# A change to a kernel

A Trainium2 kernel in Tile. Each change is traced through the code before it is run; then its result is given, and at the end why.

## The reference

~~~python
import math
import jax, jax.numpy as jnp
from jax import lax
import numpy as np
D_MODEL = 1024
BATCH = 1
SEQ = 1024
DEPTH = 1
BRANCH_WIDTH = D_MODEL
N_BRANCHES = 3
CHUNK = 128
GMLP_GROUPS = 8
GMLP_GROUP_DIM = BRANCH_WIDTH // GMLP_GROUPS
CONV_WIDTH = 31
XATTN_HEADS = 4
XATTN_HEAD_DIM = BRANCH_WIDTH // XATTN_HEADS
MEM_LEN = 256
OFF_A_U = 0
OFF_A_V = OFF_A_U + BRANCH_WIDTH
OFF_A_G = OFF_A_V + BRANCH_WIDTH
OFF_B_A = OFF_A_G + BRANCH_WIDTH
OFF_B_B = OFF_B_A + BRANCH_WIDTH
OFF_B_G = OFF_B_B + BRANCH_WIDTH
OFF_C_Q = OFF_B_G + BRANCH_WIDTH
OFF_C_G = OFF_C_Q + BRANCH_WIDTH
OFF_MERGE = OFF_C_G + BRANCH_WIDTH
N_IN = OFF_MERGE + N_BRANCHES * D_MODEL
RMS_EPS = 1e-6
LN_EPS = 1e-5
kernel_name = "hybrid_gmlp_conformer_xattn_gated_merge"
def rms_norm(x, g):
    xf = x.astype(jnp.float32)
    y = xf * lax.rsqrt(jnp.mean(xf * xf, axis=-1, keepdims=True) + RMS_EPS)
    return (y * g.astype(jnp.float32)).astype(x.dtype)
def layer_norm(x, g, b):
    xf = x.astype(jnp.float32)
    mu = jnp.mean(xf, axis=-1, keepdims=True)
    xc = xf - mu
    var = jnp.mean(xc * xc, axis=-1, keepdims=True)
    y = xc * lax.rsqrt(var + LN_EPS)
    return (y * g.astype(jnp.float32) + b.astype(jnp.float32)).astype(x.dtype)
def gmlp_spatial_gate(u, v, w_s, b_s):
    bsz, seq, width = v.shape
    n_chunks = seq // CHUNK
    mask = jnp.tril(jnp.ones((CHUNK, CHUNK), dtype=bool))
    ws = jnp.where(mask[None], w_s, 0.0).astype(v.dtype)
    vr = v.reshape(bsz, n_chunks, CHUNK, GMLP_GROUPS, GMLP_GROUP_DIM)
    sv = jnp.einsum('gts,bcsgd->bctgd', ws, vr) + b_s.T.astype(v.dtype)[None, None, :, :, None]
    return u * sv.reshape(bsz, seq, width)
def causal_depthwise_conv(x, w, b):
    k = w.astype(x.dtype)[:, None, :]
    y = lax.conv_general_dilated(
        x, k, window_strides=(1,), padding=[(CONV_WIDTH - 1, 0)],
        dimension_numbers=('NWC', 'WIO', 'NWC'), feature_group_count=x.shape[-1])
    return y + b.astype(x.dtype)
def memory_cross_attention(q, mem_n, w_kv):
    bsz, seq, _ = q.shape
    kv = jnp.einsum('bmd,de->bme', mem_n, w_kv).reshape(bsz, MEM_LEN, 2, XATTN_HEADS, XATTN_HEAD_DIM)
    k, v = kv[:, :, 0], kv[:, :, 1]
    qh = q.reshape(bsz, seq, XATTN_HEADS, XATTN_HEAD_DIM)
    scores = jnp.einsum('bshd,bmhd->bhsm', qh.astype(jnp.float32), k.astype(jnp.float32))
    probs = jax.nn.softmax(scores * (1.0 / math.sqrt(XATTN_HEAD_DIM)), axis=-1).astype(v.dtype)
    out = jnp.einsum('bhsm,bmhd->bshd', probs, v)
    return out.reshape(bsz, seq, BRANCH_WIDTH)
def setup_inputs(seed: int = 0) -> dict:
    key = jax.random.key(seed)
    ks = jax.random.split(key, 20)
    f32 = jnp.float32
    nrm = lambda k, shape, scale: jax.random.normal(k, shape, f32) * scale
    return {
        "x": nrm(ks[0], (BATCH, SEQ, D_MODEL), 1.0),
        "mem": nrm(ks[1], (BATCH, MEM_LEN, D_MODEL), 1.0),
        "norm_g": 1.0 + nrm(ks[2], (DEPTH, D_MODEL), 0.02),
        "mem_norm_g": 1.0 + nrm(ks[3], (DEPTH, D_MODEL), 0.02),
        "w_in": nrm(ks[4], (DEPTH, D_MODEL, N_IN), D_MODEL ** -0.5),
        "gmlp_ln_g": 1.0 + nrm(ks[5], (DEPTH, BRANCH_WIDTH), 0.02),
        "gmlp_ln_b": nrm(ks[6], (DEPTH, BRANCH_WIDTH), 0.02),
        "w_s": nrm(ks[7], (DEPTH, GMLP_GROUPS, CHUNK, CHUNK), CHUNK ** -0.5),
        "b_s": 1.0 + nrm(ks[8], (DEPTH, GMLP_GROUPS, CHUNK), 0.02),
        "conv_w": nrm(ks[9], (DEPTH, CONV_WIDTH, BRANCH_WIDTH), CONV_WIDTH ** -0.5),
        "conv_b": nrm(ks[10], (DEPTH, BRANCH_WIDTH), 0.02),
        "conv_ln_g": 1.0 + nrm(ks[11], (DEPTH, BRANCH_WIDTH), 0.02),
        "conv_ln_b": nrm(ks[12], (DEPTH, BRANCH_WIDTH), 0.02),
        "w_kv": nrm(ks[13], (DEPTH, D_MODEL, 2 * BRANCH_WIDTH), D_MODEL ** -0.5),
        "w_branch": nrm(ks[14], (DEPTH, N_BRANCHES, BRANCH_WIDTH, D_MODEL), BRANCH_WIDTH ** -0.5),
        "w_out": nrm(ks[15], (DEPTH, D_MODEL, D_MODEL), D_MODEL ** -0.5),
        "final_norm_g": 1.0 + nrm(ks[16], (D_MODEL,), 0.02),
    }
def reference(x, mem, norm_g, mem_norm_g, w_in, gmlp_ln_g, gmlp_ln_b, w_s, b_s,
              conv_w, conv_b, conv_ln_g, conv_ln_b, w_kv, w_branch, w_out, final_norm_g):
    W = BRANCH_WIDTH
    for l in range(DEPTH):
        h = rms_norm(x, norm_g[l])
        z = jnp.einsum('bsd,de->bse', h, w_in[l])
        u = jax.nn.gelu(z[..., OFF_A_U:OFF_A_U + W])
        v = layer_norm(jax.nn.gelu(z[..., OFF_A_V:OFF_A_V + W]), gmlp_ln_g[l], gmlp_ln_b[l])
        br_a = gmlp_spatial_gate(u, v, w_s[l], b_s[l]) * jax.nn.silu(z[..., OFF_A_G:OFF_A_G + W])
        glu = z[..., OFF_B_A:OFF_B_A + W] * jax.nn.sigmoid(z[..., OFF_B_B:OFF_B_B + W])
        c = causal_depthwise_conv(glu, conv_w[l], conv_b[l])
        c = jax.nn.silu(layer_norm(c, conv_ln_g[l], conv_ln_b[l]))
        br_b = c * jax.nn.silu(z[..., OFF_B_G:OFF_B_G + W])
        mem_n = rms_norm(mem, mem_norm_g[l])
        att = memory_cross_attention(z[..., OFF_C_Q:OFF_C_Q + W], mem_n, w_kv[l])
        br_c = att * jax.nn.silu(z[..., OFF_C_G:OFF_C_G + W])
        branches = jnp.stack([br_a, br_b, br_c], axis=2)
        proj = jnp.einsum('bsnw,nwd->bsnd', branches, w_branch[l])
        gates = jax.nn.sigmoid(z[..., OFF_MERGE:OFF_MERGE + N_BRANCHES * D_MODEL]).reshape(
            x.shape[0], x.shape[1], N_BRANCHES, D_MODEL)
        merged = jnp.einsum('bsnd,bsnd->bsd', gates, proj)
        x = x + jnp.einsum('bsd,de->bse', merged, w_out[l])
    return rms_norm(x, final_norm_g)
_first_inputs = setup_inputs
def setup_inputs(seed=0):
    import zlib
    import numpy as np
    out = dict(_first_inputs(seed))
    spreads = {}
    factors = {'norm_g': 5.557,
     'mem_norm_g': 8.0,
     'gmlp_ln_g': 8.0,
     'gmlp_ln_b': 8.0,
     'b_s': 8.0,
     'conv_b': 8.0,
     'conv_ln_g': 8.0,
     'conv_ln_b': 8.0,
     'final_norm_g': 2.86}
    for name, (base, spread) in spreads.items():
        noise = np.random.default_rng([zlib.crc32(name.encode()), seed]).standard_normal(out[name].shape)
        drawn = base * np.exp(spread * noise) if base else spread * noise
        out[name] = __import__('jax').numpy.asarray(drawn.astype(out[name].dtype))
    for name, factor in factors.items():
        out[name] = (out[name] * factor).astype(out[name].dtype)
    return out
_narrow_inputs = setup_inputs
def setup_inputs(seed=0):
    out = dict(_narrow_inputs(seed))
    wider = {'gmlp_ln_g': 5.64,
     'gmlp_ln_b': 5.6,
     'b_s': 4.4,
     'conv_b': 9.62,
     'conv_ln_g': 12.0,
     'conv_ln_b': 12.0,
     'final_norm_g': 3.23}
    for name, times in wider.items():
        mean = out[name].mean()
        out[name] = (mean + times * (out[name] - mean)).astype(out[name].dtype)
    return out
_drawn_inputs = setup_inputs
def setup_inputs(seed=0):
    import zlib
    import numpy as np
    out = dict(_drawn_inputs(seed))
    spreads = {}
    factors = {}
    for name, (base, spread) in spreads.items():
        noise = np.random.default_rng([zlib.crc32(name.encode()), seed]).standard_normal(out[name].shape)
        drawn = base * np.exp(spread * noise) if base else spread * noise
        out[name] = __import__('jax').numpy.asarray(drawn.astype(out[name].dtype))
    for name, factor in factors.items():
        out[name] = (out[name] * factor).astype(out[name].dtype)
    return out
~~~

## The kernel

This version passes the check below. Parts that the changes do not touch are left out, as marked.

~~~python
from contextlib import ExitStack
import concourse.bass as bass
import concourse.tile as tile
from concourse import mybir
from concourse.masks import make_identity
from concourse._compat import with_exitstack
F32 = mybir.dt.float32
F32R = mybir.dt.float32r
AF = mybir.ActivationFunctionType
ALU = mybir.AluOpType
AX = mybir.AxisListType
PSUM = bass.MemoryType.PSUM
DRAM = bass.MemoryType.DRAM
P = 128
D = 1024
S = 1024
KT = D // P
TT = S // P
H = 512
M = 256
MT = M // P
HEADS = 4
HD = 256
TAPS = 31
PAD = TAPS - 1
RMS_EPS = 1e-6
LN_EPS = 1e-5
BLK_U, BLK_V, BLK_GA, BLK_BA, BLK_BB, BLK_GB, BLK_Q, BLK_GC, BLK_M0 = range(9)
(COL_NORM, COL_MEMN, COL_CLG, COL_CLB, COL_CB, COL_LNG, COL_LNB) = range(0, 56, 8)
COL_CW = 56
NCOL = COL_CW + KT * TAPS
@with_exitstack
def trunk(ctx, tc, xt, x, memt, wf, wv, wkf, wkv, wbr, wb1, wo, wst, bs, cols, fng, out):
    nc = tc.nc
    V, A, G, T = nc.vector, nc.scalar, nc.gpsimd, nc.tensor
    const = ctx.enter_context(tc.tile_pool(name="const", bufs=1))
    wpool = ctx.enter_context(tc.tile_pool(name="wpool", bufs=2))
    slots = ctx.enter_context(tc.tile_pool(name="slots", bufs=NSLOT))
    small = ctx.enter_context(tc.tile_pool(name="small", bufs=2))
    dram = ctx.enter_context(tc.tile_pool(name="dram", bufs=1, space=DRAM))
    ps1 = ExitStack()
    bank1 = ps1.enter_context(tc.tile_pool(name="bank1", bufs=8, space=PSUM))
    uid = [0]
    def nm(s):
        uid[0] += 1
        return f"{s}_{uid[0]}"
    def slot(dt=F32, shape=(P, 1024), s="s"):
        return slots.tile(list(shape), dt, tag="slot", name=nm(s))
    def op(shape=(P, 2, H), s="op"):
        return wpool.tile(list(shape), F32R, tag="op", name=nm(s), bufs=NOP)
    def half(s="u"):
        return wpool.tile([P, H], F32, tag="half", name=nm(s), bufs=NHALF)
    def bank(s="b"):
        return bank1.tile([P, H], F32, tag="b", name=nm(s))
    def f(ap):
        return ap.bitcast(F32)
    def split(src, hi, lo):
        A.copy(hi, src)
        V.tensor_tensor(lo, src, f(hi), ALU.subtract)
    def keep(ins):
        tc.keep_in_program_order(ins)
    def raw_load(src, pin=False):
        raw = wpool.tile([P, 1024], F32, tag="raw", name=nm("raw"), bufs=NRAW)
        ins = nc.sync.dma_start(out=raw, in_=src)
        if pin:
            keep(ins)
        return raw
    def wchunk(src, raw=None):
        hi, lo = op((P, 1024), "whi"), op((P, 1024), "wlo")
        split(raw_load(src) if raw is None else raw, hi, lo)
        return hi, lo
    def flat(ps):
        return ps.rearrange("p a b -> p (a b)")
    def rsqrt(a, w):
        s = small.tile([P, w], F32, tag=f"rs_s{w}", name=nm("rs_s"))
        y = small.tile([P, w], F32, tag=f"rs_y{w}", name=nm("rs_y"))
        t = small.tile([P, w], F32, tag=f"rs_t{w}", name=nm("rs_t"))
        A.activation(out=s, in_=a, func=AF.Sqrt)
        V.reciprocal(out=y, in_=s)
        V.tensor_tensor(t, y, y, ALU.mult)
        V.tensor_tensor(t, t, a, ALU.mult)
        V.tensor_scalar(t, t, -0.5, 1.5, ALU.mult, ALU.add)
        V.tensor_tensor(y, y, t, ALU.mult)
        return y
    def mean_rsqrt(ssum, n, eps, ps):
        for i in range(n):
            T.matmul(ps[:, i:i + 1], ssum[:, i * P:(i + 1) * P], ones[:, 0:1], start=True, stop=True)
        a = small.tile([P, n], F32, tag=f"ms{n}", name=nm("ms"))
        V.tensor_scalar(a, ps[:, :n], 1.0 / D, eps, ALU.mult, ALU.add)
        return rsqrt(a, n)
    def spread(r, n, dst, mk):
        for i0 in range(0, n, 4):
            w = min(4, n - i0)
            ps = mk()
            for i in range(w):
                dg = small.tile([P, P], F32, tag="dg", name=nm("dg"), bufs=4)
                V.tensor_scalar(dg, ident, r[:, i0 + i:i0 + i + 1], None, ALU.mult)
                T.matmul(ps[:, i * P:(i + 1) * P], ones, dg, start=True, stop=True)
            A.copy(dst[:, i0 * P:(i0 + w) * P], ps[:, :w * P])
    def sumsq(src, acc_tile, first, w):
        if first:
            A.activation(out=acc_tile, in_=src, func=AF.Square)
        else:
            sq = slot(shape=(P, w), s="sq")
            A.activation(out=sq, in_=src, func=AF.Square)
            V.tensor_tensor(acc_tile, acc_tile, sq, ALU.add)
    def store(dst, src):
        G.dma_start(out=dst, in_=src)
    def load(src, dt=F32, shape=(P, 1024), s="ld", eng=None):
        t = slot(dt, shape, s)
        (eng or (nc.sync if dt == F32 else G)).dma_start(out=t, in_=src)
        return t
    def spill(s, dt=F32, shape=(P, S)):
        return dram.tile(list(shape), dt, name=nm(s))
    ones = const.tile([P, P], F32, name="ones")
    G.memset(ones, 1.0)
    onesd = const.tile([P, P], F32, name="onesd")
    G.memset(onesd, 1.0 / D)
    ident = const.tile([P, P], F32, name="ident")
    make_identity(nc, ident)
    col = const.tile([P, NCOL], F32, name="col")
    A.dma_start(out=col, in_=cols)
    def c1(base, k):
        return col[:, base + k:base + k + 1]
    ahead = []
    def kv_ahead(n):
        i = len(ahead)
        while i < min(n, 2 * KT):
            t = slot(s="kvraw")
            keep(nc.sync.dma_start(out=t, in_=wkf[i] if i < KT else wkv[i - KT]))
            ahead.append(t)
            i += 1
    ahead.append(slot(s="kvraw"))
    mraw = [slot(shape=(P, 4, M), s="mraw") for _ in range(2)]
    keep(nc.sync.dma_start(out=ahead[0][:, :H], in_=wkf[0][:, :H]))
    keep(nc.sync.dma_start(out=mraw[0][:, :2, :], in_=memt[0][:, :2, :]))
    keep(nc.sync.dma_start(out=mraw[0][:, 2:, :], in_=memt[0][:, 2:, :]))
    keep(nc.sync.dma_start(out=ahead[0][:, H:], in_=wkf[0][:, H:]))
    keep(nc.sync.dma_start(out=mraw[1], in_=memt[1]))
    kv_ahead(2)
    xr = [None] * KT
    def x_load(k):
        xr[k] = slot(s="xr")
        keep(nc.sync.dma_start(out=xr[k], in_=xt[k]))
# ... lines 145 to 149 left out
        src = mraw[k // 4][:, k % 4, :]
        A.activation(out=mhi[k], in_=src, func=AF.Copy, scale=c1(COL_MEMN, k))
        V.scalar_tensor_tensor(out=mlo[k], in0=src, scalar=c1(COL_MEMN, k), in1=f(mhi[k]),
                               op0=ALU.mult, op1=ALU.subtract)
    mrb = const.tile([P, M], F32, name="mrb")
# ... lines 155 to 159 left out
    def k_out(e, ps):
        hd, e2 = divmod(e, 2)
        if e2 == 0:
            kks[hd] = slot(F32R, (P, 2, 2, M), "k")
        kk = kks[hd]
        tmp = half("kt")
        V.tensor_tensor(tmp[:, :M], ps[:, :M], mrb, ALU.mult)
        split(tmp[:, :M], kk[:, 0, e2, :], kk[:, 1, e2, :])
        if e2 == 1:
            store(kdram[hd], f(kks.pop(hd)))
    late = []
    xg = [None] * KT
    def x_gain(k):
        v = xr[k][:, :H]
        xg[k] = slot(F32R, (P, 2, H), "xg")
        A.activation(out=xg[k][:, 0, :], in_=v, func=AF.Copy, scale=c1(COL_NORM, k))
        V.scalar_tensor_tensor(out=xg[k][:, 1, :], in0=v, scalar=c1(COL_NORM, k), in1=f(xg[k][:, 0, :]),
                               op0=ALU.mult, op1=ALU.subtract)
# ... lines 178 to 186 left out
        ps = bank()
# ... lines 188 to 205 left out
    B = [[[None] * 4 for _ in range(2)] for _ in range(2)]
    def x_norm(k, c):
        v = xr[k][:, c * H:(c + 1) * H]
        V.scalar_tensor_tensor(out=v, in0=v, scalar=c1(COL_NORM, k), in1=rb[:, c * H:(c + 1) * H],
                               op0=ALU.mult, op1=ALU.mult)
        q = slot(F32R, (P, 2, H), "B")
        split(v, q[:, 0, :], q[:, 1, :])
        B[k // 4][c][k % 4] = q
    nsq = 0
    def squares(n):
        nonlocal nsq
        for k in range(nsq, min(nsq + n, KT)):
            sumsq(xr[k], xsum, k == 0, S)
            nsq = k + 1
# ... lines 220 to 247 left out
    def combine(k):
        b11, b12 = xr[k][:, :H], xr[k][:, H:]
        b21, b22 = xr[k + 4][:, :H], xr[k + 4][:, H:]
        t1, t2 = half("t1"), half("t2")
        for lst, o, x0, x1 in ((T1, t1, b12, b11), (T2, t2, b22, t1), (T3, b12, b22, b12), (T4, b21, b21, t2)):
            V.tensor_tensor(o, x0, x1, ALU.subtract)
            q = slot(F32R, (P, 2, H), "T")
            split(o, q[:, 0, :], q[:, 1, :])
            lst.append(q)
    nx = 0
    vadram = spill("vad", shape=(TT, P, D))
    for th in range(2):
        va = [slot(s="va") for _ in range(4)]
        for ch in range(2):
            pst = [bank() for _ in range(4)]
            for c in range(4):
                hi, lo = wchunk(None, raw_load(wv[ch * 4 + c], True))
                for t in range(4):
                    ts_ = slice(t * P, (t + 1) * P)
                    for kk2 in range(2):
                        k = 2 * c + kk2
                        q = B[k // 4][1][k % 4] if th else xg[k]
                        ws = slice(kk2 * H, (kk2 + 1) * H)
                        for j, (a, w) in enumerate(((0, hi), (1, hi), (0, lo))):
                            T.matmul(pst[t], q[:, a, ts_], w[:, ws], start=(k == 0 and j == 0),
                                     stop=(k == KT - 1 and j == 2))
# ... lines 274 to 292 left out
        mv = small.tile([P, 4, 2], F32, tag="mv", name=nm("mv"))
        for t in range(4):
            st = small.tile([P, 2, 6], F32, tag="st", name=nm("st"))
# ... lines 296 to 298 left out
        va_a = small.tile([P, 4], F32, tag="vaa", name=nm("va_a"))
        V.tensor_scalar(va_a, mv[:, :, 1], LN_EPS, None, ALU.add)
        vr = rsqrt(va_a, 4)
        vm = small.tile([P, 4], F32, tag="vam", name=nm("va_m"))
        V.scalar_tensor_tensor(out=vm, in0=mv[:, :, 0], scalar=-1.0, in1=vr, op0=ALU.mult, op1=ALU.mult)
        for t in range(4):
            A.activation(out=va[t], in_=va[t], func=AF.Identity, scale=vr[:, t:t + 1], bias=vm[:, t:t + 1])
            store(vadram[th * 4 + t], va[t])
    pend = []
    def prod(ps, w, m, start, stop):
        for k in range(4):
            ks = slice(k * P, (k + 1) * P)
            for j, (a, b) in enumerate(((0, 0), (0, 1), (1, 0))):
                T.matmul(ps, w[:, a, ks], m[k][:, b, :], start=(start and k == 0 and j == 0),
                         stop=(stop and k == 3 and j == 2), skip_group_check=not start)
    def operand(src):
        o = op()
        split(src, o[:, 0, :], o[:, 1, :])
        return o
    def pair(blk, p, consume):
        r0, r1 = raw_load(wf[blk, 2 * p]), raw_load(wf[blk, 2 * p + 1])
        a11, a12, a21, a22 = r0[:, :H], r0[:, H:], r1[:, :H], r1[:, H:]
        s1, s2, s3, s4 = [wpool.tile([P, H], F32, tag="sum", name=nm("sum"), bufs=NSUM) for _ in range(4)]
        V.tensor_tensor(s1, a21, a22, ALU.add)
        V.tensor_tensor(s2, s1, a11, ALU.subtract)
        o11 = operand(a11)
        x, z = bank("x"), bank("z")
        prod(x, o11, B[0][0], True, True)
        p1 = half("p1")
        A.copy(p1, x)
        if pend:
            pend.pop(0)()
        o12 = operand(a12)
        V.tensor_tensor(s3, a11, a21, ALU.subtract)
        V.tensor_tensor(s4, a12, s2, ALU.subtract)
        prod(z, o12, B[1][0], True, True)
        ca, cb = slot(s="ca"), slot(s="cb")
        V.tensor_tensor(ca[:, :H], z, p1, ALU.add)
        if pend:
            pend.pop(0)()
        os2 = operand(s2)
        prod(x, os2, T2, False, True)
        u2 = half("u2")
        A.copy(u2, x)
        os1 = operand(s1)
        y = bank("y")
        prod(y, os1, T1, True, True)
        os3 = operand(s3)
        prod(x, os3, T3, False, True)
        u3 = half("u3")
        A.copy(u3, x)
        V.tensor_tensor(cb[:, H:], y, u3, ALU.add)
        o22 = operand(a22)
        os4 = operand(s4)
        def fin1():
            prod(x, o22, T4, False, True)
        def fin2():
            prod(y, os4, B[1][1], False, True)
            V.tensor_tensor(ca[:, H:], y, u2, ALU.add)
            consume(ca, cb, x)
        pend.extend((fin1, fin2))
    def apply(func):
        def go(ca, cb, x):
            A.activation(out=ca, in_=ca, func=func)
            A.activation(out=cb[:, :H], in_=x, func=func)
            A.activation(out=cb[:, H:], in_=cb[:, H:], func=func)
        return go
    def finish(ca, cb, x):
        A.copy(cb[:, :H], x)
    def kept(fn, then):
        def go(ca, cb, x):
            fn(ca, cb, x)
            then(ca, cb)
        return go
    todo = []
    def pump(n):
        while n and todo:
            try:
                next(todo[0])
                n -= 1
            except StopIteration:
                todo.pop(0)
    cdram = [spill("cd") for _ in range(KT)]
    csum = slot(s="csum")
    def conv(e, g):
        cw = COL_CW + e * TAPS
        a = slot(s="conv") if e else csum
        V.tensor_scalar(a, g, col[:, cw + PAD:cw + PAD + 1], c1(COL_CB, e), ALU.mult, ALU.add)
        yield
        for j in range(PAD):
            n = S - PAD + j
            V.scalar_tensor_tensor(out=a[:, PAD - j:], in0=g[:, :n], scalar=col[:, cw + j:cw + j + 1],
                                   in1=a[:, PAD - j:], op0=ALU.mult, op1=ALU.add)
            yield
        store(cdram[e], a)
        if e:
            V.tensor_tensor(csum, csum, a, ALU.add)
            yield
    def to_dram(dst):
        def go(p):
            def then(ca, cb):
                store(dst[2 * p], ca)
                store(dst[2 * p + 1], cb)
            return then
        return go
    def spills(s):
        return [spill(s) for _ in range(KT)]
# ... lines 406 to 408 left out
    def hold(key):
        def then(ca, cb):
            held[key] = (ca, cb)
        return then
    def glu(p):
        def then(ca, cb):
            for i, (c, sg) in enumerate(zip((ca, cb), held.pop("b"))):
                V.tensor_tensor(c, c, sg, ALU.mult)
                todo.append(conv(2 * p + i, c))
        return then
    gate = {}
    def spatial_load(p):
        ws = small.tile([P, 2, P], F32, tag="ws", name=nm("ws"))
        bsb = small.tile([P, 2, P], F32, tag="bsb", name=nm("bsb"))
        keep(nc.sync.dma_start(out=ws, in_=wst[:, 2 * p:2 * p + 2, :]))
        keep(nc.sync.dma_start(out=bsb.rearrange("p g t -> p (g t)"),
                               in_=bs[:, 2 * p * P:(2 * p + 2) * P].broadcast_to([P, 2 * P])))
        G.affine_select(out=ws, in_=ws, pattern=[[0, 2], [1, P]], compare_op=ALU.is_ge, fill=0.0, base=0,
                        channel_multiplier=-1)
        gate[p] = (ws, bsb)
    def spatial_bias(p):
        ws, bsb = gate[p]
        ps = bank("ws")[:, :2 * P]
        T.matmul(ps, ones, ws.rearrange("p g t -> p (g t)"), start=True, stop=True)
        for i in range(2):
            V.scalar_tensor_tensor(out=bsb[:, i, :], in0=ps[:, i * P:(i + 1) * P], scalar=c1(COL_LNB, 2 * p + i),
                                   in1=bsb[:, i, :], op0=ALU.mult, op1=ALU.add)
    def hold_u(p):
        def then(ca, cb):
            held["u"] = (ca, cb)
            spatial_bias(p)
        return then
    vas = {}
    def va_load(g):
        va = slot(shape=(P, TT, P), s="va")
        nc.sync.dma_start(out=va, in_=vadram[:, :, g * P:(g + 1) * P].rearrange("t p d -> p t d"))
        return va
    def ugate(p):
        def then(ca, cb):
            ws, bsb = gate.pop(p)
            for i, (c, u) in enumerate(zip((ca, cb), held.pop("u"))):
                V.tensor_tensor(c, c, u, ALU.mult)
                g = 2 * p + i
                va = vas.pop(g, None) or va_load(g)
                for hf in range(2):
                    ps = bank("sp")
                    for t in range(4):
                        T.matmul(ps[:, t * P:(t + 1) * P], va[:, 4 * hf + t, :], ws[:, i, :], start=True, stop=True)
                    ps4 = ps.rearrange("p (a b) -> p a b", b=P)
                    V.scalar_tensor_tensor(out=ps4, in0=ps4, scalar=c1(COL_LNG, g),
                                           in1=bsb[:, i:i + 1, :].broadcast_to([P, 4, P]),
                                           op0=ALU.mult, op1=ALU.add)
                    hs = slice(hf * H, (hf + 1) * H)
                    V.tensor_tensor(c[:, hs], c[:, hs], ps, ALU.mult)
            to_dram(udram)(p)(ca, cb)
        return then
    W11, W12, W21, W22 = range(4)
    SUMS = {"1": (W11,), "2": (W12,), "6": (W11, W21, W22), "5": (W21, W22), "7": (W11, W21), "4": (W22,),
            "3": (W11, W12, W21, W22)}
    sdram = {(i, j): [dram.tile([P, 2 * H], F32, name=nm("sw")) for _ in range(2)] for i in SUMS for j in range(2)}
    def wsum(i, j):
        t = slot(F32R, s="ws")
        for n, b in enumerate(SUMS[i]):
            src = wb1[2 * b + j]
            if n:
                G.dma_start(out=f(t), in_=src, accum_op=ALU.add)
            else:
                nc.sync.dma_start(out=f(t), in_=src)
            yield
        hi = slot(F32R, s="wsh")
        split(f(t), hi, t)
        yield
        store(sdram[i, j][0], f(hi))
        store(sdram[i, j][1], f(t))
        yield
    sums = [wsum(i, j) for i in SUMS for j in range(2)]
    def spump(n):
        while n and sums:
            try:
                next(sums[0])
                n -= 1
            except StopIteration:
                sums.pop(0)
    bra = {}
    sig, silu, gelu = apply(AF.Sigmoid), apply(AF.Silu), apply(AF.Gelu_apprx_tanh)
    for p in range(4):
        for i, (blk, fn, then) in enumerate((
            (BLK_BB, sig, hold("b")),
            (BLK_BA, finish, glu(p)),
            (BLK_U, gelu, hold_u(p)),
            (BLK_GA, silu, ugate(p)),
            (BLK_GC, silu, to_dram(sgcdram)(p)),
            (BLK_GB, silu, to_dram(sgbdram)(p)),
# ... lines 502 to 505 left out
        )):
# ... lines 507 to 509 left out
            if i == 2:
                spatial_load(p)
            spump(1)
            pair(blk, p, kept(fn, then))
            if i == 3:
                for g in range(2 * p, 2 * p + NVA):
                    vas[g] = va_load(g)
            pump(PUMP[i])
            spump(SPUMP)
    ready = {}
    order = [(n, d) for n in (0, 2) for d in range(KT)]
    raws = []
    def fetch(upto):
        for i in range(len(raws), min(upto, len(order))):
            raws.append(raw_load(wbr[order[i][0] // 2, order[i][1]], True))
    def weights(n, d):
        i = order.index((n, d))
        fetch(i + 1)
        return wchunk(None, raws[i])
    bhi, blo = [None] * KT, [None] * KT
    def branch_tile(e, val):
        bhi[e] = slot(F32R, s="bhi")
        blo[e] = slot(F32R, s="blo")
        split(val, bhi[e], blo[e])
    kv = {}
    def kv_load(hd):
        kv[hd] = (load(kdram[hd], F32R, (P, 2, 2, M), "k"), load(vdram[hd], F32R, (P, 2, MT, HD), "v"))
    for d in range(NRDY):
        ready[0, d] = weights(0, d)
    pend.pop(0)()
    for e in range(NPRE):
        branch_tile(e, bra[e])
    kv_load(0)
    pend.pop(0)()
    ps1.close()
    psum = ctx.enter_context(tc.tile_pool(name="psum", bufs=4, space=PSUM))
    def acc(shape=(P, 2, H)):
        return psum.tile(list(shape), F32, tag="acc", name=nm("acc"))
    def misc():
        return acc()[:, 0, :]
    def proj(n, d, xhi, xlo, between=None):
        hi, lo = ready.pop((n, d), None) or weights(n, d)
        fetch(order.index((n, d)) + 1 + NFETCH)
        ps = acc()
        for k in range(KT):
            if k == 4 and between:
                between()
            ks = slice(k * P, (k + 1) * P)
            for j, (w, m) in enumerate(((hi, xhi), (hi, xlo), (lo, xhi))):
                for hf in range(2):
                    T.matmul(ps[:, hf, :], w[:, ks], m[k][:, hf * H:(hf + 1) * H],
                             start=(k == 0 and j == 0), stop=(k == KT - 1 and j == 2))
        return flat(ps)
    def merge(n, d, between=None):
        g = load(gdram[n][d], s="gate")
        ps = proj(n, d, bhi, blo, between)
        V.tensor_tensor(g, ps, g, ALU.mult)
        return g
    unit = {}
    brcdram = spills("brc")
    def tokens(src, hd, tb, s):
        t = slot(shape=(P, 2, H), s=s)
        for d in range(2):
            nc.sync.dma_start(out=t[:, d, :], in_=src[2 * hd + d][:, tb * H:(tb + 1) * H])
        return t
    def att_q(n):
        hd, tb = divmod(n, 2)
        if hd not in kv:
            kv_load(hd)
        qh, ql = slot(F32R, (P, 2, H), "qh"), slot(F32R, (P, 2, H), "ql")
        for d in range(2):
            qf = wpool.tile([P, H], F32, tag="sum", name=nm("qf"), bufs=NSUM)
            nc.sync.dma_start(out=qf, in_=qdram[2 * hd + d][:, tb * H:(tb + 1) * H])
            split(qf, qh[:, d, :], ql[:, d, :])
        unit[n] = (qh, ql)
    def att_softmax(n):
        q = unit.pop(n)
        kk = kv[n // 2][0]
        ps = acc((P, 4, M))
        for i in range(4):
            for d in range(2):
                for j, (a, b) in enumerate(((0, 0), (1, 0), (0, 1))):
                    T.matmul(ps[:, i, :], q[a][:, d, i * P:(i + 1) * P], kk[:, b, d, :],
                             start=(d == 0 and j == 0), stop=(d == 1 and j == 2))
        nmx = small.tile([P, 4], F32, tag="nmx", name=nm("nmx"))
        V.tensor_reduce(out=nmx, in_=ps, axis=AX.X, op=ALU.max)
        A.mul(nmx, nmx, -1.0 / 16.0)
        ex = slot(shape=(P, 4, M), s="ex")
        sm = small.tile([P, 4], F32, tag="sm", name=nm("sm"))
        for i in range(4):
            A.activation(out=ex[:, i, :], in_=ps[:, i, :], func=AF.Exp, bias=nmx[:, i:i + 1], scale=1.0 / 16.0,
                         accum_out=sm[:, i:i + 1])
        rc = small.tile([P, 4], F32, tag="rc", name=nm("rc"))
        V.reciprocal(out=rc, in_=sm)
# ... lines 604 to 606 left out
    def att_probs(n):
        ex = unit.pop(n)
        ps = acc((P, MT, H))
        for m in range(MT):
            for i in range(4):
                T.transpose(ps[:, m, i * P:(i + 1) * P], ex[:, i, m * P:(m + 1) * P], ident)
        hi = slot(F32R, (P, MT, H), "phi")
        lo = slot(F32R, (P, MT, H), "plo")
        split(ps, hi, lo)
        unit[n] = (hi, lo)
    def att_out(n):
        hd, tb = divmod(n, 2)
        p2 = unit.pop(n)
        vv = kv[hd][1]
        sg = tokens(sgcdram, hd, tb, "sgc")
        ps = acc()
        for d in range(2):
            for m in range(MT):
                for j, (a, b) in enumerate(((0, 0), (0, 1), (1, 0))):
                    T.matmul(ps[:, d, :], vv[:, a, m, d * P:(d + 1) * P], p2[b][:, m, :],
                             start=(m == 0 and j == 0), stop=(m == MT - 1 and j == 2))
        V.tensor_tensor(sg, ps, sg, ALU.mult)
        if n < NSPILL:
            for d in range(2):
                store(brcdram[2 * hd + d][:, tb * H:(tb + 1) * H], sg[:, d, :])
        else:
            unit[n] = sg
    NU = 2 * HEADS
    def events(i):
        for n, at in enumerate(ATT):
            if at == i:
                att_softmax(n)
                if n + 1 < NU:
                    att_q(n + 1)
        for n, at in enumerate(ATT):
            if at + 2 == i:
                att_out(n)
            if at + 1 == i:
                att_probs(n)
# ... lines 646 to 657 left out
    for e in range(KT):
        if 2 * (e // 2) < NSPILL:
            branch_tile(e, load(brcdram[e], s="brc"))
        else:
            bhi[e] = slot(F32R, s="bhi")
            blo[e] = slot(F32R, s="blo")
            for tb in range(2):
                hs = slice(tb * H, (tb + 1) * H)
                split(unit[2 * (e // 2) + tb][:, e % 2, :], bhi[e][:, hs], blo[e][:, hs])
    cm = []
    csq = crb = crs = None
    def conv_rstd():
        nonlocal crs
        crs = mean_rsqrt(csq, TT, LN_EPS, misc())
    def center(e):
        V.tensor_tensor(cm[e], cm[e], csum, ALU.subtract)
        sumsq(cm[e], csq, e == 0, S)
    def normed(e):
        V.scalar_tensor_tensor(out=cm[e], in0=cm[e], scalar=c1(COL_CLG, e), in1=crb, op0=ALU.mult, op1=ALU.mult)
        A.activation(out=cm[e], in_=cm[e], func=AF.Silu, bias=c1(COL_CLB, e))
        sg = load(sgbdram[e], s="sgb", eng=G)
        V.tensor_tensor(cm[e], cm[e], sg, ALU.mult)
    for d in range(KT):
        g = merge(2, d, conv_rstd if d == 4 else None)
        V.tensor_tensor(merged[d], merged[d], g, ALU.add)
        if d == 0:
            cm = [load(cdram[e], s="cm", eng=G) for e in range(KT)]
            ps = acc()
            for hf in range(2):
                T.matmul(ps[:, hf, :], onesd, csum[:, hf * H:(hf + 1) * H], start=True, stop=True)
            A.copy(csum, flat(ps))
            csq = slot(s="csq")
        if d < 4:
            center(2 * d)
            center(2 * d + 1)
        if d == 4:
            crb = slot(s="crb")
            spread(crs, TT, crb, misc)
            normed(0)
        elif d > 4:
            for e in range(3 * d - 14, min(3 * d - 11, KT)):
                normed(e)
    def wsplit(r):
        hi, lo = slot(F32R, (P, 2, H), "ohi"), slot(F32R, (P, 2, H), "olo")
        split(r, hi, lo)
        return hi, lo
    def wpair(o):
        return [(t[0][:, i, :], t[1][:, i, :]) for t in o for i in range(2)]
    def wbase(c):
        return wpair([wsplit(raw_load(wo[c + j], True).rearrange("p (a b) -> p a b", b=H)) for j in range(2)])
    def wraw(c):
        r = []
        for j in range(2):
            t = slot(shape=(P, 2, H), s="wr")
            keep(nc.sync.dma_start(out=t, in_=wo[c + j].rearrange("p (a b) -> p a b", b=H)))
            r.append(t)
        return r
    def swload(i, tag):
        r = []
        for j in range(2):
            hl = []
            for v in range(2):
                t = op((P, 1024), "sw") if tag else slot(F32R, s="sw")
                keep(nc.sync.dma_start(out=f(t), in_=sdram[i, j][v]))
                hl.append(t)
            r += [(hl[0][:, k * H:(k + 1) * H], hl[1][:, k * H:(k + 1) * H]) for k in range(2)]
        return r
    def top(v, neg=False):
        q = slot(F32R, (P, 2, H), "q")
        if neg:
            A.mul(q[:, 0, :], v, -1.0)
            V.scalar_tensor_tensor(out=q[:, 1, :], in0=v, scalar=-1.0, in1=f(q[:, 0, :]), op0=ALU.mult,
                                   op1=ALU.subtract)
        else:
            split(v, q[:, 0, :], q[:, 1, :])
        return q[:, 0, :], q[:, 1, :]
    def top2(v):
        hi = wpool.tile([P, H], F32R, tag="sum", name=nm("bhi"), bufs=NSUM)
        lo = wpool.tile([P, H], F32R, tag="half", name=nm("blo"), bufs=NHALF)
        split(v, hi, lo)
        return hi, lo
    def oprod(ps, a, w, start):
        for t in range(4):
            ts_ = slice(t * P, (t + 1) * P)
            for k in range(4):
                for j, (i, n) in enumerate(((0, 0), (1, 0), (0, 1))):
                    T.matmul(ps[t], a[k][i][:, ts_], w[k][n], start=(start and k == 0 and j == 0),
                             stop=(k == 3 and j == 2), skip_group_check=not start)
    def gates(r, c):
        t = []
        for j in range(2):
            g = slot(shape=(P, 2, H), s="gate")
            for v in range(2):
                nc.sync.dma_start(out=g[:, v, :], in_=gdram[1][4 * r + 2 * j + v][:, c * H:(c + 1) * H])
            t += [g[:, 0, :], g[:, 1, :]]
        return t
    def copies(ps, mk):
        r = [mk() for _ in range(4)]
        for o, v in zip(r, ps):
            A.copy(o, v)
        return r
    def blend(r, c, ps, add, o):
        g = gates(r, c)
        for t in range(4):
            v = ps[t]
            if add:
                V.tensor_tensor(add[t], v, add[t], ALU.add)
                v = add[t]
            V.tensor_tensor(g[t], v, g[t], ALU.mult)
            m = merged[4 * r + t][:, c * H:(c + 1) * H]
            V.tensor_tensor(m, m, g[t], o)
    b11, b21 = [[cm[4 * r + k][:, :H] for k in range(4)] for r in range(2)]
    b12, b22 = [[cm[4 * r + k][:, H:] for k in range(4)] for r in range(2)]
    sw1 = swload("1", True)
    o11 = [top2(v) for v in b11]
    sw2 = swload("2", False)
    pxy = [acc() for _ in range(4)]
    px, py = [[pxy[2 * i + j][:, v, :] for j in range(2) for v in range(2)] for i in range(2)]
    oprod(px, sw1, o11, True)
    o21 = [top(v) for v in b21]
    t1 = [slot(shape=(P, 2, H), s="t1") for _ in range(2)]
    t1 = [t1[k // 2][:, k % 2, :] for k in range(4)]
    for k in range(4):
        V.tensor_tensor(t1[k], b12[k], b11[k], ALU.subtract)
    p1 = [wpool.tile([P, 1024], F32, tag="raw", name=nm("p1"), bufs=NRAW) for _ in range(2)]
    p1 = copies(px, lambda it=iter(range(4)): (lambda k: p1[k // 2][:, (k % 2) * H:(k % 2 + 1) * H])(next(it)))
    oprod(py, sw2, o21, True)
    sw6 = swload("6", True)
    for k in range(4):
        V.tensor_tensor(b11[k], t1[k], b22[k], ALU.subtract)
    o6 = [top(v) for v in b11]
    blend(0, 0, py, p1, ALU.add)
    oprod(px, sw6, o6, False)
    sw5 = swload("5", False)
    o5 = [top(v, True) for v in t1]
    u2 = copies(px, lambda: wpool.tile([P, H], F32, tag="sum", name=nm("u2"), bufs=NSUM))
    oprod(py, sw5, o5, True)
    sw7 = swload("7", True)
    for k in range(4):
        V.tensor_tensor(b12[k], b22[k], b12[k], ALU.subtract)
    o7 = [top(v) for v in b12]
    oprod(px, sw7, o7, False)
    sw4 = swload("4", False)
    for k in range(4):
        V.tensor_tensor(b21[k], b11[k], b21[k], ALU.add)
    o4 = [top(v, True) for v in b21]
    u3 = copies(px, lambda: half("u3"))
    blend(1, 1, py, u3, ALU.subtract)
    oprod(px, sw4, o4, False)
    sw3 = swload("3", True)
    o3 = [top(v) for v in b22]
    w11 = wbase(0)
    blend(1, 0, px, None, ALU.subtract)
    oprod(py, sw3, o3, False)
    w21 = wbase(2)
    blend(0, 1, py, u2, ALU.add)
    gf = merged
    def gop(v):
        o = op()
        split(v, o[:, 0, :], o[:, 1, :])
        return o[:, 0, :], o[:, 1, :]
    def gop2(v):
        hi = wpool.tile([P, H], F32R, tag="sum", name=nm("ahi"), bufs=NSUM)
        lo = wpool.tile([P, H], F32R, tag="half", name=nm("alo"), bufs=NHALF)
        split(v, hi, lo)
        return hi, lo
    def quad(r, c):
        return [gf[4 * r + k][:, c * H:(c + 1) * H] for k in range(4)]
    def sub(dst, x0, x1):
        for o, u, v in zip(dst, x0, x1):
            V.tensor_tensor(o, u, v, ALU.subtract)
    ys = [None] * TT
    fs = small.tile([P, TT, 2], F32, tag="fs", name="fs", bufs=1)
    def yload(r):
        for t in range(4 * r, 4 * r + 4):
            ys[t] = slot(s="y")
            keep(nc.sync.dma_start(out=ys[t], in_=x[t * P:(t + 1) * P, :]))
    def yadd(r, c, ps, last=0):
        cs = slice(c * H, (c + 1) * H)
        for t in range(4):
            i = 4 * r + t
            v = ys[i][:, cs]
            V.tensor_tensor(v, v, ps[t], ALU.add)
            if last:
                sq = wpool.tile([P, 1024], F32, tag="raw", name=nm("fsq"), bufs=NRAW)
                A.activation(out=sq[:, :H], in_=v, func=AF.Square, accum_out=fs[:, i, c:c + 1])
                V.tensor_tensor(v, v, fg[:, cs], ALU.mult)
            if last == 2:
                a = small.tile([P, 1], F32, tag="fa", name=nm("fa"))
                V.tensor_tensor(a, fs[:, i, 0:1], fs[:, i, 1:2], ALU.add)
                V.tensor_scalar(a, a, 1.0 / D, RMS_EPS, ALU.mult, ALU.add)
                rr = rsqrt(a, 1)
                rows = slice(i * P, (i + 1) * P)
                if i == 3:
                    A.activation(out=ys[i][:, H:], in_=ys[i][:, H:], func=AF.Copy, scale=rr)
                    A.dma_start(out=out[rows, H:], in_=ys[i][:, H:])
                    V.tensor_scalar(ys[i][:, :H], ys[i][:, :H], rr, None, ALU.mult)
                    nc.sync.dma_start(out=out[rows, :H], in_=ys[i][:, :H])
                else:
                    A.activation(out=ys[i], in_=ys[i], func=AF.Copy, scale=rr)
                    nc.sync.dma_start(out=out[rows, :], in_=ys[i])
    a11, a12, a21, a22 = quad(0, 0), quad(1, 0), quad(0, 1), quad(1, 1)
    o = [gop(v) for v in a11]
    oprod(px, o, w11, True)
    o = [gop2(v) for v in a12]
    r12, r11, r22 = wraw(4), wraw(0), wraw(6)
    yload(0)
    fg = load(fng.broadcast_to([P, D]), s="fg")
    s1 = [slot(shape=(P, 2, H), s="s1") for _ in range(2)]
    s1 = [s1[k // 2][:, k % 2, :] for k in range(4)]
    for k in range(4):
        V.tensor_tensor(s1[k], a21[k], a22[k], ALU.add)
    yadd(0, 0, px)
    oprod(py, o, w21, True)
    sub(r11, r12, r11)
    t2 = [slot(shape=(P, 2, H), s="t2") for _ in range(2)]
    sub(t2, r22, r11)
    sub(a21, a11, a21)
    sub(a11, s1, a11)
    o, w = [gop(v) for v in a11], wpair([wsplit(r) for r in t2])
    yadd(0, 0, py, 1)
    oprod(px, o, w, False)
    o, w = [gop2(v) for v in s1], wpair([wsplit(r) for r in r11])
    yadd(0, 1, px)
    oprod(py, o, w, True)
    sub(r12, r22, r12)
    o, w = [gop(v) for v in a21], wpair([wsplit(r) for r in r12])
    yload(1)
    r21 = wraw(2)
    yadd(1, 1, py)
    oprod(px, o, w, False)
    sub(r21, r21, t2)
    o, w = [gop2(v) for v in a22], wpair([wsplit(r) for r in r21])
    yadd(1, 1, px, 1)
    oprod(px, o, w, False)
    sub(a12, a12, a11)
    o, w = [gop(v) for v in a12], wpair([wsplit(r) for r in r22])
    yadd(1, 0, px, 2)
    oprod(py, o, w, False)
    yadd(0, 1, py, 2)
SPUMP = 1
NVA = 2
SQ0 = 8
E0 = 2
E1 = 4
XLAG = 4
NAHEAD = 5
NSPILL = 2
ATT = (1, 3, 5, 7, 9, 11, 12, 13)
EQ = 7
NPRE = 3
NRDY = 2
NFETCH = 3
NSLOT = 39
NRAW = 3
NOP = 6
NSUM = 4
NHALF = 4
PUMPA = 8
PUMP = (6, 4, 6, 3, 6, 8, 6, 6, 5, 7)
def _pack_f(w):
    import numpy as np
    n = w.shape[1] // P
    return np.ascontiguousarray(w.reshape(KT, P, n, P).transpose(2, 1, 0, 3)).reshape(n, P, KT * P)
def _pack_t(w):
    import numpy as np
    return np.ascontiguousarray(w.reshape(4, 2, P, 2, H).transpose(3, 0, 2, 1, 4)).reshape(8, P, 2 * H)
def _col(v):
    return v.reshape(KT, P).T
def kernel(**inputs):
# ... lines 928 to 954 left out
    arrays = {k: np.ascontiguousarray(v) for k, v in arrays.items()}
    nc = bacc.Bacc("TRN2", target_bir_lowering=False, num_devices=1, dynamic_dma_scratch_size=4096)
    args = [nc.dram_tensor(k, v.shape, mybir.dt.from_np(v.dtype), kind="ExternalInput").ap() for k, v in arrays.items()]
    out = nc.dram_tensor("out_0", (S, D), F32, kind="ExternalOutput").ap()
# ... lines 959 to 963 left out
~~~

## The check

Each version is built for the chip and then run in the instruction-level simulator with its race detector on. The run must end, and the outputs must be finite and agree with the reference within bounds. A version can fail by a data race, a semaphore race, a deadlock, NaN or inf, wrong values, a read of memory that it has not written, or a refusal by the build. The simulator fills memory that was never written with NaN and refuses most reads of bytes that still belong to an earlier tile. Tile gives a tile its slot at its first write; tiles of one tag take their slots in the order in which the code first writes them, while other ready work may be reordered; a deadlock over slots is found when the kernel is built. The race detector takes semaphore waits and drains, with what follows from them, as order. Queue order serves between TensorE's matmuls and transposes, except in the row-tile case below; on another engine it does not order a compute instruction's write after an earlier compute instruction's read, whatever the distance. It also counts as data races, when nothing orders them, two engines on one PSUM bank and 32-partition quadrant, reads included; two matmuls from different row tiles of one tiling mode into one bank and quadrant; and two Pool instructions in which different Q7 cores both read or both write the same 16 partitions, the cores being counted from each operand's start partition. A wait on an engine's compute instruction covers its earlier compute instructions. Most reads of SBUF or PSUM bytes last written under another tensor's name are refused, padding included.

## Change 1, to the kernel above

~~~diff
--- before.py
+++ after.py
@@ -462,26 +462,29 @@
                     V.tensor_tensor(c[:, hs], c[:, hs], ps, ALU.mult)
             to_dram(udram)(p)(ca, cb)
         return then
-    W11, W12, W21, W22 = range(4)
-    SUMS = {"1": (W11,), "2": (W12,), "6": (W11, W21, W22), "5": (W21, W22), "7": (W11, W21), "4": (W22,),
-            "3": (W11, W12, W21, W22)}
-    sdram = {(i, j): [dram.tile([P, 2 * H], F32, name=nm("sw")) for _ in range(2)] for i in SUMS for j in range(2)}
-    def wsum(i, j):
+    SUMB = {"1": (0,), "2": (2,), "6": (0, 4, 6), "5": (4, 6), "7": (0, 4), "4": (6,), "3": (0, 2, 4, 6)}
+    SUMO = {"1": (0,), "2": (2,), "6": (0, 4, 6), "5": (0, 4), "7": (4, 6), "4": (0, 2, 4, 6), "3": (6,)}
+    sdram = {(w, i, j): [dram.tile([P, 2 * H], F32, name=nm("sw")) for _ in range(2)]
+             for w in range(2) for i in SUMB for j in range(2)}
+    unstored = []
+    def flush():
+        while unstored:
+            store(*unstored.pop(0))
+    def wsum(w, i, j):
         t = slot(F32R, s="ws")
-        for n, b in enumerate(SUMS[i]):
-            src = wb1[2 * b + j]
+        for n, b in enumerate((SUMB, SUMO)[w][i]):
+            src = (wb1, wo)[w][b + j]
             if n:
                 G.dma_start(out=f(t), in_=src, accum_op=ALU.add)
             else:
                 nc.sync.dma_start(out=f(t), in_=src)
+                flush()
             yield
         hi = slot(F32R, s="wsh")
         split(f(t), hi, t)
+        unstored.extend(((sdram[w, i, j][0], f(hi)), (sdram[w, i, j][1], f(t))))
         yield
-        store(sdram[i, j][0], f(hi))
-        store(sdram[i, j][1], f(t))
-        yield
-    sums = [wsum(i, j) for i in SUMS for j in range(2)]
+    sums = [wsum(w, i, j) for w in range(2) for i in SUMB for j in range(2)]
     def spump(n):
         while n and sums:
             try:
@@ -489,6 +492,8 @@
                 n -= 1
             except StopIteration:
                 sums.pop(0)
+                if not sums:
+                    flush()
     bra = {}
     sig, silu, gelu = apply(AF.Sigmoid), apply(AF.Silu), apply(AF.Gelu_apprx_tanh)
     for p in range(4):
@@ -516,6 +521,7 @@
                     vas[g] = va_load(g)
             pump(PUMP[i])
             spump(SPUMP)
+    spump(10 ** 6)
     ready = {}
     order = [(n, d) for n in (0, 2) for d in range(KT)]
     raws = []
@@ -697,28 +703,13 @@
         elif d > 4:
             for e in range(3 * d - 14, min(3 * d - 11, KT)):
                 normed(e)
-    def wsplit(r):
-        hi, lo = slot(F32R, (P, 2, H), "ohi"), slot(F32R, (P, 2, H), "olo")
-        split(r, hi, lo)
-        return hi, lo
-    def wpair(o):
-        return [(t[0][:, i, :], t[1][:, i, :]) for t in o for i in range(2)]
-    def wbase(c):
-        return wpair([wsplit(raw_load(wo[c + j], True).rearrange("p (a b) -> p a b", b=H)) for j in range(2)])
-    def wraw(c):
-        r = []
-        for j in range(2):
-            t = slot(shape=(P, 2, H), s="wr")
-            keep(nc.sync.dma_start(out=t, in_=wo[c + j].rearrange("p (a b) -> p a b", b=H)))
-            r.append(t)
-        return r
-    def swload(i, tag):
+    def swload(w, i, tag):
         r = []
         for j in range(2):
             hl = []
             for v in range(2):
                 t = op((P, 1024), "sw") if tag else slot(F32R, s="sw")
-                keep(nc.sync.dma_start(out=f(t), in_=sdram[i, j][v]))
+                keep(nc.sync.dma_start(out=f(t), in_=sdram[w, i, j][v]))
                 hl.append(t)
             r += [(hl[0][:, k * H:(k + 1) * H], hl[1][:, k * H:(k + 1) * H]) for k in range(2)]
         return r
@@ -768,9 +759,9 @@
             V.tensor_tensor(m, m, g[t], o)
     b11, b21 = [[cm[4 * r + k][:, :H] for k in range(4)] for r in range(2)]
     b12, b22 = [[cm[4 * r + k][:, H:] for k in range(4)] for r in range(2)]
-    sw1 = swload("1", True)
+    sw1 = swload(0, "1", True)
     o11 = [top2(v) for v in b11]
-    sw2 = swload("2", False)
+    sw2 = swload(0, "2", False)
     pxy = [acc() for _ in range(4)]
     px, py = [[pxy[2 * i + j][:, v, :] for j in range(2) for v in range(2)] for i in range(2)]
     oprod(px, sw1, o11, True)
@@ -782,34 +773,34 @@
     p1 = [wpool.tile([P, 1024], F32, tag="raw", name=nm("p1"), bufs=NRAW) for _ in range(2)]
     p1 = copies(px, lambda it=iter(range(4)): (lambda k: p1[k // 2][:, (k % 2) * H:(k % 2 + 1) * H])(next(it)))
     oprod(py, sw2, o21, True)
-    sw6 = swload("6", True)
+    sw6 = swload(0, "6", True)
     for k in range(4):
         V.tensor_tensor(b11[k], t1[k], b22[k], ALU.subtract)
     o6 = [top(v) for v in b11]
     blend(0, 0, py, p1, ALU.add)
     oprod(px, sw6, o6, False)
-    sw5 = swload("5", False)
+    sw5 = swload(0, "5", False)
     o5 = [top(v, True) for v in t1]
     u2 = copies(px, lambda: wpool.tile([P, H], F32, tag="sum", name=nm("u2"), bufs=NSUM))
     oprod(py, sw5, o5, True)
-    sw7 = swload("7", True)
+    sw7 = swload(0, "7", True)
     for k in range(4):
         V.tensor_tensor(b12[k], b22[k], b12[k], ALU.subtract)
     o7 = [top(v) for v in b12]
     oprod(px, sw7, o7, False)
-    sw4 = swload("4", False)
+    sw4 = swload(0, "4", False)
     for k in range(4):
         V.tensor_tensor(b21[k], b11[k], b21[k], ALU.add)
     o4 = [top(v, True) for v in b21]
     u3 = copies(px, lambda: half("u3"))
     blend(1, 1, py, u3, ALU.subtract)
     oprod(px, sw4, o4, False)
-    sw3 = swload("3", True)
+    sw3 = swload(0, "3", True)
     o3 = [top(v) for v in b22]
-    w11 = wbase(0)
+    w = swload(1, "1", False)
     blend(1, 0, px, None, ALU.subtract)
     oprod(py, sw3, o3, False)
-    w21 = wbase(2)
+    wn = swload(1, "2", False)
     blend(0, 1, py, u2, ALU.add)
     gf = merged
     def gop(v):
@@ -823,21 +814,21 @@
         return hi, lo
     def quad(r, c):
         return [gf[4 * r + k][:, c * H:(c + 1) * H] for k in range(4)]
-    def sub(dst, x0, x1):
-        for o, u, v in zip(dst, x0, x1):
-            V.tensor_tensor(o, u, v, ALU.subtract)
+    def sums4(dst, x0, x1, o=ALU.subtract):
+        for d, u, v in zip(dst, x0, x1):
+            V.tensor_tensor(d, u, v, o)
     ys = [None] * TT
     fs = small.tile([P, TT, 2], F32, tag="fs", name="fs", bufs=1)
     def yload(r):
         for t in range(4 * r, 4 * r + 4):
             ys[t] = slot(s="y")
             keep(nc.sync.dma_start(out=ys[t], in_=x[t * P:(t + 1) * P, :]))
-    def yadd(r, c, ps, last=0):
+    def yadd(r, c, ps, last=0, o=ALU.add):
         cs = slice(c * H, (c + 1) * H)
         for t in range(4):
             i = 4 * r + t
             v = ys[i][:, cs]
-            V.tensor_tensor(v, v, ps[t], ALU.add)
+            V.tensor_tensor(v, v, ps[t], o)
             if last:
                 sq = wpool.tile([P, 1024], F32, tag="raw", name=nm("fsq"), bufs=NRAW)
                 A.activation(out=sq[:, :H], in_=v, func=AF.Square, accum_out=fs[:, i, c:c + 1])
@@ -858,44 +849,41 @@
                     nc.sync.dma_start(out=out[rows, :], in_=ys[i])
     a11, a12, a21, a22 = quad(0, 0), quad(1, 0), quad(0, 1), quad(1, 1)
     o = [gop(v) for v in a11]
-    oprod(px, o, w11, True)
-    o = [gop2(v) for v in a12]
-    r12, r11, r22 = wraw(4), wraw(0), wraw(6)
+    oprod(px, o, w, True)
+    o, w = [gop2(v) for v in a12], wn
+    wn = swload(1, "6", False)
     yload(0)
     fg = load(fng.broadcast_to([P, D]), s="fg")
     s1 = [slot(shape=(P, 2, H), s="s1") for _ in range(2)]
     s1 = [s1[k // 2][:, k % 2, :] for k in range(4)]
-    for k in range(4):
-        V.tensor_tensor(s1[k], a21[k], a22[k], ALU.add)
+    sums4(s1, a21, a22)
+    sums4(a21, a11, a21)
+    sums4(a11, s1, a11)
     yadd(0, 0, px)
-    oprod(py, o, w21, True)
-    sub(r11, r12, r11)
-    t2 = [slot(shape=(P, 2, H), s="t2") for _ in range(2)]
-    sub(t2, r22, r11)
-    sub(a21, a11, a21)
-    sub(a11, s1, a11)
-    o, w = [gop(v) for v in a11], wpair([wsplit(r) for r in t2])
+    oprod(py, o, w, True)
+    o, w = [gop(v) for v in a11], wn
+    wn = swload(1, "5", False)
     yadd(0, 0, py, 1)
     oprod(px, o, w, False)
-    o, w = [gop2(v) for v in s1], wpair([wsplit(r) for r in r11])
-    yadd(0, 1, px)
+    o, w = [gop2(v) for v in s1], wn
+    wn = swload(1, "7", False)
+    yadd(0, 1, px, 0, ALU.subtract)
     oprod(py, o, w, True)
-    sub(r12, r22, r12)
-    o, w = [gop(v) for v in a21], wpair([wsplit(r) for r in r12])
+    o, w = [gop(v) for v in a21], wn
+    wn = swload(1, "4", False)
     yload(1)
-    r21 = wraw(2)
     yadd(1, 1, py)
     oprod(px, o, w, False)
-    sub(r21, r21, t2)
-    o, w = [gop2(v) for v in a22], wpair([wsplit(r) for r in r21])
-    yadd(1, 1, px, 1)
+    o, w = [gop2(v) for v in a22], wn
+    wn = swload(1, "3", False)
+    yadd(1, 1, px, 1, ALU.subtract)
     oprod(px, o, w, False)
-    sub(a12, a12, a11)
-    o, w = [gop(v) for v in a12], wpair([wsplit(r) for r in r22])
+    sums4(a12, a12, a11, ALU.add)
+    o, w = [gop(v) for v in a12], wn
     yadd(1, 0, px, 2)
     oprod(py, o, w, False)
     yadd(0, 1, py, 2)
-SPUMP = 1
+SPUMP = 2
 NVA = 2
 SQ0 = 8
 E0 = 2
~~~

### Trace

1. Hunks in order.
- `SUMB`/`SUMO` replace `SUMS`. `sdram` grows from 28 to 56 DRAM tiles, keyed `(w, i, j)`. `wsum` gains `w` and reads `wb1` or `wo`. Its stores are queued in `unstored` and issued by `flush()`.
- `spump` flushes when `sums` becomes empty.
- `spump(10 ** 6)` is added after the pair loop.
- `wsplit`, `wpair`, `wbase`, `wraw` go; `swload` gains `w`.
- Seven branch calls pass 0; `w11`, `w21` become `swload(1, "1"/"2", False)`, tag "slot".
- `sub` becomes `sums4` with an op; `yadd` gains an op.
- The output product is rewritten with preloaded weights and new signs. `SPUMP` goes 1 to 2.

2. Does `SUMB` keep the old branch sums? The old index was `2 * b + j` with b = 0..3, so W11, W12, W21, W22 were chunks 0, 2, 4, 6. Old "6" = (W11, W21, W22) becomes (0, 4, 6); "5" (4, 6); "7" (0, 4); "4" (6); "3" all four. All seven agree.

3. Which blocks of `wo` are chunks 0, 2, 4, 6? `_pack_t` puts the column half first and the row pair second, and the old code used `wbase(0)` as w11, `wbase(2)` as w21, `wraw(4)` as r12, `wraw(6)` as r22. So 0 = W11, 2 = W21, 4 = W12, 6 = W22. The `wo` argument's preparation is left out, but the diff does not touch it. The sums stored for w = 1: "6" = W11+W12+W22, "5" = W11+W12, "7" = W12+W22, "4" = all, "3" = W22.

4. Is the signed algebra right? New operands: s1 = a21 - a22 (default subtract), then a21 := a11 - a21, then a11 := s1 - a11. The order matters: a21 is read by s1 before it is overwritten, and the old a11 is read by a21 before a11 changes. Call S2 = a21 - a22 - a11 with the original values.
- px = a11·W11, added to Y(0,0); py = a12·W21, added to Y(0,0). Correct.
- px then adds S2·(W11+W12+W22), and Y(0,1) subtracts px. py restarts as s1·(W11+W12). At the end py adds (a12+S2)·W22 and Y(0,1) adds py. Coefficients: W11: -a11 - S2 + s1 = 0; W12: -S2 + s1 = a11; W22: -S2 + a12 + S2 = a12. W11 cancels and a11·W12 + a12·W22 remains, as it should.
- Y(1,1) = py - px after px adds (a11-a21)(W12+W22). W11: s1 - a11 - S2 = 0. W12: s1 - S2 - a11 + a21 = a21. W22: -S2 - a11 + a21 = a22. Correct.
- Y(1,0) = px plus a22·(all): W11: a11+S2+a22 = a21; W12: S2+a11-a21+a22 = 0; W22: the same zero; W21: a22. Correct.

5. Do the weights reach the right product? The rotation gives w = "1" with a11, "2" with a12, "6" with the new a11, "5" with s1, "7" with a21, "4" with a22, "3" with a12. `o, w = [gop2(v) for v in a12], wn` takes a12 before `sums4(a12, a12, a11, ALU.add)`. Each list from `swload` has four (hi, lo) pairs in the order j, k, and `oprod` reads `w[k][n]`. The chunk's `(a b)` halves are the two row tiles, as the old `rearrange` had them. The rotation agrees with step 4.

6. Are the last `yadd` calls per block still final? (0,0): py with 1; (0,1): px plain, py with 2; (1,1): py plain, px with 1; (1,0): px with 2. Squares and the multiply by `fg` follow the complete value, and the 2s come after the 1s of the same rows.

7. Is every `sdram` tile written before it is read? Steps per `wsum` are its length plus one; the lengths total 14 per j per w, so 28·2 + 28 = 84 steps. The last generator's split leaves two entries in `unstored`; its StopIteration pops it and `if not sums: flush()` stores them. If n ran out after the last yield, `spump(10 ** 6)` comes back for it. Middle trip: the next generator's load is followed by `flush()`, which stores the previous pair. First trip: `unstored` is empty. All 56 tiles are stored before the first `swload`.

8. Is a deferred store reading changed bytes? `f(hi)` and `f(t)` belong to tiles whose release follows the store, because Tile makes a release depend on all accessors. The store follows the in-place `split(f(t), hi, t)` by tracked dependence. The accumulate DMA is on Pool after the sync load into the same tile; the Trainium skill's DMA page says an accumulate needs the earlier DMA's semaphore and that accumulating is SWDGE only. Tile generates that wait and `G.dma_start` is the right queue.

9. Can the load-before-flush order deadlock over slots? The new `t` asks for a slot while the old `t` and `hi` await stores written later. Those stores depend only on the split and need no slot, so Pool may issue them while the load waits. No cycle comes from this.

10. Does a half-done sum squeeze the main loop? Long-lived: 12 tiles of B, 16 of T, `csum`: 29. At the tight place, the first write of `ca` in the GC pair: held u 2, GA's ca and cb 2, va 2, one sum `t`, the new `ca`: 37. Convolutions add tiles, but the running one needs no further slot and can finish ahead; a waiting one keeps its input, so one or two more: 38 or 39 of `NSLOT = 39`. For p = 2 the new count there is 24·3 + 1 = 73 steps, inside "4" of w = 1, holding only `t`. A `t` with its `hi` can be stored without further slots. By p = 3 (more than 84 steps) all sums are over. Some pair lines are left out, so the backlog cannot be fixed exactly; the printed lines show a fit without margin.

11. Is the tail tighter? "1" and "2" take four slots each where `wbase` took four hi/lo slots each. "6" takes four where `wraw` took six. With merged 8, "1", "2", "6" 12, y 4, fg 1, s1 2 and "5" 4 the sum is 31. The extra `t2` and split tiles are gone, so pressure falls. Pinned sync loads wait on releases by earlier products only.

12. Are the removed names still needed? No printed line uses `sub`, `wbase`, `wraw`, `wsplit`, `SUMS` or the W names. Matmul operands remain F32R tiles, and the PSUM accumulators and `start` flags keep their sequence.

13. Forecast: the algebra closes by coefficients and the data flow through `sdram` closes by `spump(10 ** 6)` with `flush()`. The riskiest new access is the late store of the last sum, closed by `if not sums: flush()`. The residual risk is a slot deadlock in the pair loop, which step 10 counts as fitting. A pass is expected.

Verdict before the run: it passes the check (chance of passing: 77 in 100).

### Result

The version passed the check. It also gave the right result on a Trainium2 chip.

## Why change 1 passed

A near version produced NaN or inf:

~~~text
NonfiniteError: sw_399_1593 has 131072 nan elements, 100%
~~~

From that version to this one:

~~~diff
--- before.py
+++ after.py
@@ -522,4 +522,5 @@
             pump(PUMP[i])
             spump(SPUMP)
+    spump(10 ** 6)
     ready = {}
     order = [(n, d) for n in (0, 2) for d in range(KT)]
@@ -883,5 +884,5 @@
     oprod(py, o, w, False)
     yadd(0, 1, py, 2)
-SPUMP = 1
+SPUMP = 2
 NVA = 2
 SQ0 = 8
~~~

The easiest place to break is the producer of `sdram`: a `wsum` step runs only when `spump` is called, while `swload` reads all 56 tiles unconditionally.

The queue needs 84 steps: 56 loads or accumulates plus 28 splits. Each pair calls `spump(1)` and `spump(SPUMP)`. Ten blocks per `p` is likely, since `PUMP` has ten entries (the tuple of blocks in the pair loop is partly left out), giving 40 pairs. With `SPUMP = 1` that is 80 steps, ending on the split of `(1, "4", 1)`. Its two stores would stay in `unstored`, since `flush()` runs only with the next sum's load or when `sums` empties, and both "3" sums for `wo` would never start: likely six unwritten tiles.

The near version lacks `spump(10 ** 6)` and has `SPUMP = 1`. Its message names an `sw` tile with 131072 elements, 128 × 1024, all NaN: one whole tile never stored. `nm("sw")` names both the DRAM tile and the `swload` tile.

Here `SPUMP = 2` would give 120 steps, and `spump(10 ** 6)` finishes the queue whatever the number of pairs; `if not sums:` then flushes the last pair. The rule comes from the code and the check: the simulator fills memory that was never written with NaN. Either line alone is not run.

The trace in hindsight. The forecast was right. Step 7 decided it: 84 steps, 56 tiles, and `spump(10 ** 6)` with the last `flush()` before the first `swload`. It did not count the pairs; step 10 did, at three steps each, and found the sums over by `p = 3`, which holds for `SPUMP = 2`. Neither step showed that at `SPUMP = 1` the pump alone would fall short.

Step 11 is false in "wait on releases by earlier products only": tag "slot" also holds the `gates` tiles, last read by `V.tensor_tensor(m, m, g[t], o)`.

Step 10's 37 and 73 recount correctly, but it rests on left-out pair lines and a guessed convolution backlog; the build settles that no slot deadlock arises. Step 3 relied on unprinted preparation of `wo`; the correct result settles it.

To carry over. When stores are made by a generator pumped from a loop and deferred to its next step, count the steps needed against the steps pumped, and find the line that drains the rest and flushes the last stores before the first read.
